# A change to a kernel

A Trainium2 kernel in raw Bass. Each change is traced through the code before it is run; then its result is given, and at the end why.

## The inputs

From the reference program:

~~~python
D_MODEL = 1024
BATCH = 1
SEQ = 256
DEPTH = 2
GRID_W = 64
CTX_LEN = 256
HEAD_DIM = 64
N_Q_HEADS = 12
N_KV_HEADS = 4
Q_PER_KV = N_Q_HEADS // N_KV_HEADS
ATTN_WIDTH = N_Q_HEADS * HEAD_DIM
KV_WIDTH = N_KV_HEADS * HEAD_DIM
N_FOURIER_GROUPS = 4
FOURIER_GROUP_DIM = 64
FOURIER_WIDTH = N_FOURIER_GROUPS * FOURIER_GROUP_DIM
MIX_WIDTH = ATTN_WIDTH + FOURIER_WIDTH
EVEN_IN_WIDTH = ATTN_WIDTH + 2 * KV_WIDTH + FOURIER_WIDTH
EVEN_SPLITS = (ATTN_WIDTH, ATTN_WIDTH + KV_WIDTH, ATTN_WIDTH + 2 * KV_WIDTH)
CONV_WIDTH = D_MODEL
CONV_K = 3
D_FF = 2816
N_EXPERTS = 8
TOP_K = 2
D_EXPERT = 3584
Q_BLOCK = 128
ROPE_THETA = 10000.0
ROPE_AXIS_DIM = HEAD_DIM // 2
NORM_EPS = 1e-6
N_EVEN = (DEPTH + 1) // 2
N_ODD = DEPTH // 2
kernel_name = 'hybrid_fourier_gqa_shortconv_moe_dit'
_drawn_inputs = setup_inputs
def setup_inputs(seed: int = 0) -> dict:
    key = jax.random.key(seed)
    ks = jax.random.split(key, 21)
    D = D_MODEL
    f32 = jnp.float32
    return {
        'x': jax.random.normal(ks[0], (BATCH, SEQ, D), f32),
        'c': jax.random.normal(ks[1], (BATCH, D), f32),
        'ctx': jax.random.normal(ks[2], (BATCH, CTX_LEN, D), f32),
        'c_ctx': jax.random.normal(ks[3], (D,), f32),
        'ada_w': _normal(ks[4], (DEPTH, D, 6 * D), D),
        'ada_b': 0.02 * jax.random.normal(ks[5], (DEPTH, 6 * D), f32),
        'norm_w': 1.0 + 0.05 * jax.random.normal(ks[6], (DEPTH, 4, D), f32),
        'e_w_in': _normal(ks[7], (N_EVEN, D, EVEN_IN_WIDTH), D),
        'e_q_gain': 1.0 + 0.05 * jax.random.normal(ks[8], (N_EVEN, HEAD_DIM), f32),
        'e_k_gain': 1.0 + 0.05 * jax.random.normal(ks[9], (N_EVEN, HEAD_DIM), f32),
        'e_w_out': _normal(ks[10], (N_EVEN, MIX_WIDTH, D), MIX_WIDTH),
        'e_ffn_gate': _normal(ks[11], (N_EVEN, D, D_FF), D),
        'e_ffn_up': _normal(ks[12], (N_EVEN, D, D_FF), D),
        'e_ffn_down': _normal(ks[13], (N_EVEN, D_FF, D), D_FF),
        'o_w_in': _normal(ks[14], (N_ODD, D, 3 * CONV_WIDTH), D),
        'o_conv_w': _normal(ks[15], (N_ODD, CONV_K, CONV_WIDTH), CONV_K),
        'o_w_out': _normal(ks[16], (N_ODD, CONV_WIDTH, D), CONV_WIDTH),
        'o_router': _normal(ks[17], (N_ODD, D, N_EXPERTS), D),
        'o_exp_gate': _normal(ks[18], (N_ODD, N_EXPERTS, D, D_EXPERT), D),
        'o_exp_up': _normal(ks[19], (N_ODD, N_EXPERTS, D, D_EXPERT), D),
        'o_exp_down': _normal(ks[20], (N_ODD, N_EXPERTS, D_EXPERT, D), D_EXPERT),
    }
def setup_inputs(seed=0):
    import zlib
    import numpy as np
    out = dict(_drawn_inputs(seed))
    spreads = {}
    factors = {'e_q_gain': 3.7, 'e_k_gain': 2.891}
    for name, (base, spread) in spreads.items():
        noise = np.random.default_rng([zlib.crc32(name.encode()), seed]).standard_normal(out[name].shape)
        drawn = base * np.exp(spread * noise) if base else spread * noise
        out[name] = jnp.asarray(drawn.astype(out[name].dtype))
    for name, factor in factors.items():
        out[name] = (out[name] * factor).astype(out[name].dtype)
    return out
~~~

## The kernel

This version passes the check below. Parts that the changes do not touch are left out, as marked.

~~~python
from contextlib import ExitStack
import numpy as np
import concourse.bass as bass
from concourse import mybir
P = 128
D = 1024
KD = D // P
SEQ = 256
TB = SEQ // P
CTX = 256
NKB = (SEQ + CTX) // P
HD = 64
NQ, NKV = 12, 4
PAIRS = NQ // 2
AW, KW, FW = NQ * HD, NKV * HD, 256
FG = 64
GRID_W = 64
D_FF = 2816
NF = D_FF // P
E = 8
DE = 3584
NFE = DE // P
EPS = 1e-6
SCALE = HD ** -0.5
RING = 7
# ... lines 26 to 40 stand in the diff
ALU = mybir.AluOpType
ACT = mybir.ActivationFunctionType
AX = mybir.AxisListType.X
ADA1_FROM = 3
def stream_order():
    order = [("mod", 0), ("mod", 2), ("win", 0), ("mod", 1), ("mod", 3), ("win", 1), ("win", 2)]
    ada0 = [("ada0", s, h) for s in range(4) for h in range(2)]
    ada1 = [("ada1", s, h) for s in range(6) for h in range(2)]
    order += ada0[:6] + [("wout", j) for j in range(2)] + ada0[6:]
    for u in range(NF // 2):
        order.append(("gu", u))
        if u >= ADA1_FROM:
            order += ada1[u - ADA1_FROM:u - ADA1_FROM + 1] if u < ADA1_FROM + 6 else []
    order += [("down", j) for j in range(-(-NF // 4))]
    for j in range(6):
        order += [("owin", j), ada1[6 + j]]
    order += [("owout", j) for j in range(2)]
    return order
ORDER = stream_order()
AT = {what: n for n, what in enumerate(ORDER)}
BASE = len(ORDER)
GU_UNITS = NFE // 2
PER_EXPERT = GU_UNITS + NFE // 4
UNITS = BASE + E * PER_EXPERT
assert len(WIDTHS) <= 8
HALF = UNIT // 2
HALVES = 2 * PER_EXPERT
HOME = [0, 1, 2, 3, 4, 5, 6, 7, 8, 9, 10, 11, 12, 13, 14, 15,
        0, 1, 2, 3, 6, 7, 8, 9, 10, 11, 12, 13, 14, 15, 4, 5,
        6, 7, 8, 9, 10, 11, 12, 13, 14, 15]
HOMES = max(HOME) + 1
STAYS = [HOME.count(h) for h in range(HOMES)]
STAY = [HOME[:p].count(HOME[p]) for p in range(HALVES)]
LAST_HOME = HOME[HALVES - 1]
BY_HALVES = [u for u in range(PER_EXPERT) if HOME[2 * u] >= 2 * RING or u in (2 * RING // 2 + 1, PER_EXPERT - 2)]
def signals(p):
    return p % 2 == 0 or p // 2 in BY_HALVES
LANDS = [sum(HOME[p] == h and signals(p) for p in range(HALVES)) for h in range(HOMES)]
LAND = [sum(HOME[q] == HOME[p] and signals(q) for q in range(p)) for p in range(HALVES)]
RETURNED = 96
assert len(HOME) == HALVES and HOME[:2 * RING] == list(range(2 * RING))
def ring_slot(home):
    return (BASE + home // 2) % RING
def base_units(s):
    return (BASE - s + RING - 1) // RING
# ... lines 86 to 92 stand in the diff
        def sb(name, shape, dt=F32):
            return ctx.enter_context(nc.sbuf_tensor(name, shape, dt))
        def sem(name):
            return ctx.enter_context(nc.semaphore(name))
        ring = sb("ring", [P, RING, UNIT])
        x = sb("x", [P, TB, D])
        hT = sb("hT", [P, KD, SEQ])
        xn = sb("xn", [P, TB, D])
        aT = sb("aT", [P, NFE * SEQ])
        hTe = sb("hTe", [P, KD, SEQ])
        wide_acc = sb("acc", [P, 8 * D])
        acc = wide_acc[:, 0:6 * D]
        gg = wide_acc[:, 6 * D:8 * D].rearrange("p (i d) -> p i d", i=2)
        vec = sb("vec", [P, V_END])
        cst = sb("cst", [P, C_END])
        silu_c = sb("silu_c", [P, KD, 2])
        ab = sb("ab", [P, 5, 2, KD])
        mods0 = sb("mods0", [P, 2, KD, 2])
        stat = sb("stat", [P, 128])
        eps = sb("eps", [P, 1])
        widths_at = sb("widths_at", [1, 1], I32)
        row_of = sb("row_of", [P, TB * 2])
        row_at = sb("row_at", [P, TB * 2], I32)
        token_at = sb("token_at", [P, 2, E], I32)
        rows_store = nc.dram_tensor("rows_store", (SEQ, D), F32).ap()
        y_store = nc.dram_tensor("y_store", (SEQ * E, D), F32).ap()
        slot_table = nc.dram_tensor("slot_table", (SEQ * E, 2), F32).ap()
        ps = ctx.enter_context(nc.psum_tensor("ps", [P, 8, BANK], F32))
# ... lines 121 to 159 left out
        before, beats = acc[:, 5632:5760], acc[:, 5760:5888]
# ... lines 161 to 195 left out
        sel_ok, gather_ps, hTe_act, hTe_dve = (
            sem(n) for n in ("sel_ok", "gather_ps", "hTe_act", "hTe_dve"))
        e_ps, e_silu, e_a, eT_ps, eT_ok, selT_ok, ye_ps, ye_act, ye_dve = (
            sem(n) for n in ("e_ps", "e_silu", "e_a", "eT_ps", "eT_ok", "selT_ok", "ye_ps", "ye_act", "ye_dve"))
# ... lines 200 to 224 left out
        def result(width, b):
            if WIDTHS.index(width) < WIDE:
# ... lines 227 to 249 left out
        def _(sp):
# ... lines 251 to 276 left out
            for p in range(HALVES):
# ... lines 278 to 280 left out
                elif home < 2 * RING:
                    sp.wait_ge(used[ring_slot(home)], base_units(ring_slot(home)))
                elif home == 2 * RING:
# ... lines 284 to 306 left out
        def _(pool):
# ... lines 308 to 328 left out
            pool.wait_ge(table_empty, 16)
            pool.memset(zeros, 0.0).then_inc(pchain, 1)
            pool.wait_ge(pchain, 4)
            pool.wait_ge(gu_ps, NF)
            pool.dma_start(y_store.rearrange("(p r) d -> p r d", p=P),
                           zeros.unsqueeze(1).to_broadcast([P, SEQ * E // P, D])).then_inc(y_zero, 16)
            pool.wait_ge(x_ok, 4 * TB)
            for i in range(2):
                pool.dma_start(gg[:, i, :], norm_w[4 + 2 * i + 1:4 + 2 * i + 2, :].to_broadcast([P, D])).then_inc(rows_in, 16)
            pool.wait_ge(red_ps, 13)
            pool.dma_start(ramp, late[:, 0:257]).then_inc(late_in, 16)
            pool.dma_start(acc[:, 5632:5888], late[:, 257:513]).then_inc(late_in, 16)
            pool.wait_ge(xn_ok, 5 * TB)
            pool.dma_start(rows_store.rearrange("(b p) d -> p b d", p=P), xn[:, :, :]).then_inc(rows_out_s, 16)
            pool.wait_ge(table_empty, 16)
            pool.wait_ge(entries_ok, 1)
            for b in range(TB):
                for j in range(2):
                    pool.indirect_dma_start(
                        out=slot_table, in_=entry[:, b, j, :], in_offset=None,
                        out_offset=bass.IndirectOffsetOnAxis(ap=row_at[:, 2 * b + j:2 * b + j + 1], axis=0),
                    ).then_inc(table_s, 16)
            pool.wait_ge(table_s, 16 * 2 * TB)
            by_slot = slot_table.rearrange("(s e) w -> s (e w)", e=E)
            def load_list(o):
                s0, n = LAYOUTS[o]
# ... lines 355 to 364 stand in the diff
            pool.wait_ge(rows_out_s, 16)
            def fetch_rows(e):
                if e == 1:
                    pool.wait_ge(rows_free, 1)
                pool.wait_ge(gather_ps, 4 * e)
                for b in range(TB):
                    pool.indirect_dma_start(
                        out=xn[:, b, :], out_offset=None, in_=rows_store,
# ... lines 373 to 379 stand in the diff
            def fetch_results(dst, j, back):
                for b in range(TB):
                    pool.indirect_dma_start(
                        out=dst[:, b, :], out_offset=None, in_=y_store,
                        in_offset=bass.IndirectOffsetOnAxis(ap=row_at[:, 2 * b + j:2 * b + j + 1], axis=0),
                    ).then_inc(back, 16)
            pool.wait_ge(gather_ps, 4 * E)
            pool.wait_ge(returned, RETURNED * E)
            fetch_results(y_sum, 0, y_back)
            pool.wait_ge(e_ps, E * GU_UNITS)
            fetch_results(y_more, 1, y_more_back)
        @block.scalar
        def _(act):
            links = [0]
            def link(ins):
                links[0] += 1
                ins.then_inc(achain, 1)
                act.wait_ge(achain, links[0])
            def rms(src, junk, st, n):
                link(act.activation(junk, src, ACT.Square, accum_out=st[0]))
                act.activation(st[1], st[0], ACT.Sqrt, bias=eps[:, 0:1], scale=1.0 / n).then_inc(root, 1)
            act.wait_ge(small_in, 32)
            act.activation(silu_c[:, :, :], vec[:, V_C:V_C + 2 * KD].rearrange("p (k v) -> p k v", v=2),
                           ACT.Silu).then_inc(silu_ok, 1)
            act.wait_ge(eps_ok, 1)
            act.wait_ge(x_in_s, 16)
# ... lines 406 to 432 left out
            for blk in range(8):
# ... lines 434 to 442 left out
                elif blk >= 6:
# ... lines 444 to 542 left out
            which = act.alloc_register("act_which")
# ... lines 544 to 548 left out
            with act.Fori(0, E) as e:
                act.reg_alu(which, widths, 7, ALU.bitwise_and)
                act.reg_alu(widths, widths, 3, ALU.logical_shift_right)
                def take_turned(u):
                    act.wait_ge(eT_ps, e * GU_UNITS + u + 1)
                    act.activation(aT_e[:, u, :, :].rearrange("p b n -> p (b n)"), ps[:, 6 + u % 2, :],
                                   ACT.Copy).then_inc(eT_ok, 1)
                def silu_units(wide):
                    for u in range(GU_UNITS):
                        act.wait_ge(e_ps, e * GU_UNITS + u + 1)
                        q = 2 * (u % 2)
                        act.activation(gated_e[:, u % 2, :, :], ps[:, q:q + 2, 0:SEQ], ACT.Silu).then_inc(e_silu, 1)
                        if u and not wide:
                            take_turned(u - 1)
                    if wide:
                        act.sem_inc(eT_ok, GU_UNITS)
                    else:
                        take_turned(GU_UNITS - 1)
                with act.If_lt(which, WIDE):
# ... lines 568 to 583 left out
                def store_blocks(width):
# ... lines 585 to 587 left out
                    for b, (s0, n) in enumerate(BLOCKS[width]):
# ... lines 589 to 595 left out
                def store_from(i):
                    blocks = BLOCKS[WIDTHS[i]]
                    later = [n for n in range(i + 1, len(WIDTHS)) if BLOCKS[WIDTHS[n]] != blocks]
                    if not later:
                        store_blocks(WIDTHS[i])
                        return
                    with act.If_lt(which, later[0]):
                        store_blocks(WIDTHS[i])
# ... lines 604 to 611 left out
        def _(dve):
# ... lines 613 to 620 left out
            def norm_rows(src, dst, st):
# ... lines 622 to 624 left out
                dve.tensor_scalar(dst, src, st[2], None, ALU.mult).then_inc(xn_ok, 1)
# ... lines 626 to 629 left out
            def shift_scale(h):
# ... lines 631 to 633 left out
                link(dve.tensor_tensor(mods0[:, :, ks, :], ps[:, 6, 0:32].rearrange("p (s k v) -> p s k v", s=2, v=2)[:, :, ks, :],
                                       b0.unsqueeze(3).to_broadcast([P, 2, KD // 2, 2]), ALU.add))
                for v in range(2):
                    dve.tensor_copy(ab[:, v, 1, ks], mods0[:, 0, ks, v])
                    last = dve.scalar_tensor_tensor(out=ab[:, v, 0, ks], in0=mods0[:, 1, ks, v], scalar=1.0,
                                                    in1=vec[:, V_G + ks.start:V_G + ks.stop], op0=ALU.add, op1=ALU.mult)
                    if v == 0:
                        link(last)
                        dve.wait_ge(raw_act, 4)
                        for k in range(ks.start, ks.stop):
                            dve.tensor_scalar(hT[:, k, :], hT[:, k, :], ab[:, 0, 0, k:k + 1], ab[:, 0, 1, k:k + 1],
                                              ALU.mult, ALU.add).then_inc(hT_dve, 1)
# ... lines 646 to 655 left out
            def ada_unit(layer, s, h, parts=range(4), cols=slice(0, D)):
# ... lines 657 to 662 left out
                for k in parts:
                    last = dve.scalar_tensor_tensor(out=dst, in0=slot(what)[:, k * D:(k + 1) * D][:, cols],
                                                    scalar=silu_c[:, 4 * h + k, 0:1], in1=dst,
                                                    op0=ALU.mult, op1=ALU.add)
# ... lines 667 to 674 left out
            def head_block(blk):
# ... lines 676 to 683 left out
                dve.tensor_reduce(hcols(0, blk), heads, AX, ALU.add).then_inc(ssum, 1)
                dve.wait_ge(qk_root, blk + 1)
                link(dve.reciprocal(hcols(2, blk), hcols(1, blk)))
                link(dve.tensor_tensor(heads, ps[:, blk, 0:nh * HD].rearrange("p (h d) -> p h d", d=HD),
                                       hcols(2, blk).unsqueeze(2).to_broadcast([P, nh, HD]), ALU.mult))
                if 2 <= blk < NKB:
                    dve.tensor_tensor(heads, heads, gain_t[:, 1, 0:1, :].to_broadcast([P, nh, HD]),
                                      ALU.mult).then_inc(head_ok, 1)
                    return
                b = blk % 2
                dve.tensor_tensor(roped[:, 0:nh * HD].rearrange("p (h d) -> p h d", d=HD), heads,
                                  rope_t[:, w, 0, b:b + 1, :].to_broadcast([P, nh, HD]), ALU.mult)
                for a in range(2):
# ... lines 697 to 699 left out
                    last = dve.tensor_tensor(to, part, tab.unsqueeze(1).to_broadcast([P, nh, 2, 16]), ALU.mult)
                link(last)
                dve.tensor_tensor(dst, roped[:, 0:nh * HD], rotated[:, 0:nh * HD], ALU.add).then_inc(head_ok, 1)
                dve.wait_ge(head_ok, blk + 1)
            dve.wait_ge(tables_in, 64)
            for w in range(2):
                for c in range(2):
                    last = dve.tensor_tensor(rope_t[:, w, c, :, :], rope_t[:, w, c, :, :],
                                             gain_t[:, w, c:c + 1, :].to_broadcast([P, TB, HD]), ALU.mult)
            link(last)
            head_block(0)
            for n, blks in enumerate([(1, 2, 3), (4, 5), (6,)]):
# ... lines 712 to 714 left out
            for n in range(TB * NQ + 6):
# ... lines 716 to 725 left out
                if 0 <= m < TB * NQ:
                    dve.wait_ge(prob, m + 1)
                    link(dve.reciprocal(att[:, 2, m:m + 1], att[:, 1, m:m + 1]))
                    dve.tensor_scalar(probs[:, m % 4, :], probs[:, m % 4, :], att[:, 2, m:m + 1], None,
                                      ALU.mult).then_inc(norm_p, 1)
# ... lines 731 to 735 left out
            def gate_half(i, bank):
                half = gg[:, i // 2, (i % 2) * BANK:(i % 2 + 1) * BANK]
                dve.tensor_tensor(half, half, ps[:, bank, :], ALU.mult).then_inc(red_ok, 1)
            def rows_out(bank):
                dve.tensor_copy(red_rows, ps[:, bank, :]).then_inc(rows_ok, 1)
            def factors(pre, bank, g):
# ... lines 742 to 745 left out
                dve.scalar_tensor_tensor(out=blocks(ab[:, pre, 0, :]), in0=src[:, 2:4, :], scalar=1.0,
                                         in1=blocks(vec[:, V_G + KD * g:V_G + KD * (g + 1)]), op0=ALU.add,
                                         op1=ALU.mult).then_inc(red_ok, 1)
# ... lines 749 to 760 left out
            def add_y(post, b):
                st = post_stat(post, b)
                for h in range(2):
                    dve.wait_ge(y_sq, 2 * (TB * post + b) + h + 1)
                    cols = slice(h * BANK, (h + 1) * BANK)
                    dve.tensor_tensor(xn[:, b, cols], y_bank(post, b)[:, h, :], gg[:, post % 2, cols], ALU.mult)
# ... lines 767 to 769 left out
                for h in range(2):
                    cols = slice(h * BANK, (h + 1) * BANK)
                    dve.scalar_tensor_tensor(out=x[:, b, cols], in0=xn[:, b, cols], scalar=st[2], in1=x[:, b, cols],
                                             op0=ALU.mult, op1=ALU.add).then_inc(x_ok, 1)
            def post_pre(post, pre, last_factors=None):
                for b in range(TB):
# ... lines 776 to 780 left out
                    for k in range(KD // 2, KD):
                        dve.tensor_scalar(hT[:, k, b * P:(b + 1) * P], ps[:, 5 + 2 * b, (k % 4) * P:(k % 4 + 1) * P],
                                          ab[:, pre, 0, k:k + 1], ab[:, pre, 1, k:k + 1], ALU.mult,
                                          ALU.add).then_inc(hT_dve, 1)
# ... lines 785 to 788 left out
            for j in range(NF):
                dve.wait_ge(silu_out, j + 1)
                dve.tensor_tensor(aT[:, j * SEQ:(j + 1) * SEQ], gated[:, j % 4, :], ps[:, j % 4, SEQ:2 * SEQ],
                                  ALU.mult).then_inc(a_ok, 1)
# ... lines 793 to 804 left out
            for j in range(KD):
                r = j % 2
                dve.wait_ge(c_out, j + 1)
                link(dve.tensor_tensor(conv_in[:, r, 1:SEQ + 1], conv_c[:, r, :], ps[:, 2 * r + 1, 0:SEQ], ALU.mult))
                link(dve.tensor_scalar(conv_s[:, r, :], conv_in[:, r, 0:SEQ], vec[:, V_CONV + j:V_CONV + j + 1],
                                       None, ALU.mult))
                for t in (1, 2):
                    c = V_CONV + KD * t + j
                    link(dve.scalar_tensor_tensor(out=conv_s[:, r, :], in0=conv_in[:, r, t:t + SEQ],
                                                  scalar=vec[:, c:c + 1], in1=conv_s[:, r, :], op0=ALU.mult,
                                                  op1=ALU.add))
                dve.tensor_tensor(aT[:, j * SEQ:(j + 1) * SEQ], conv_s[:, r, :], ps[:, 2 * r, 0:SEQ],
                                  ALU.mult).then_inc(z_ok, 1)
# ... lines 818 to 829 left out
            dve.tensor_tensor(router_s, router, ab[:, 4, 0, :].unsqueeze(2).to_broadcast([P, KD, E]), ALU.mult)
            link(dve.tensor_tensor(shift_r, router.rearrange("p k e -> p e k"),
                                   ab[:, 4, 1, :].unsqueeze(1).to_broadcast([P, E, KD]), ALU.mult))
            dve.tensor_reduce(shift_sum, shift_r, AX, ALU.add).then_inc(router_ok, 1)
# ... lines 834 to 842 left out
            for b in range(TB):
                dve.wait_ge(logit_ps, b + 1)
                last = dve.scalar_tensor_tensor(out=logit[:, b, :], in0=ps[:, 3 * b, 0:E],
                                                scalar=pre_stat(4, b)[2], in1=shift_logit, op0=ALU.mult, op1=ALU.add)
# ... lines 847 to 850 left out
            dve.tensor_tensor(duel[:, :, :, 0, :], others, selves, ALU.is_ge)
            link(dve.tensor_tensor(duel[:, :, :, 1, :], others, selves, ALU.is_gt))
            both = duel.rearrange("p b e h f -> p b (e h f)")
            link(dve.tensor_tensor(both, both, beats.unsqueeze(1).to_broadcast([P, TB, 2 * E * E]), ALU.mult))
            link(dve.tensor_reduce(rank, duel.rearrange("p b e h f -> p b e (h f)"), AX, ALU.add))
# ... lines 856 to 858 left out
            link(dve.tensor_tensor(rank, second, logit, ALU.mult))
            dve.tensor_reduce(rt[:, 1, :], rank, AX, ALU.add)
# ... lines 861 to 863 left out
            link(dve.scalar_tensor_tensor(out=slot_of, in0=ps[:, 1, 0:TB * E].rearrange("p (b e) -> p b e", b=TB),
                                          scalar=1.0, in1=chosen, op0=ALU.add, op1=ALU.mult))
# ... lines 866 to 873 left out
            link(dve.tensor_scalar(wsum, count, float(WIDTHS[0]), None, ALU.is_gt))
            for w in WIDTHS[1:-1]:
                link(dve.scalar_tensor_tensor(out=wsum, in0=count, scalar=float(w), in1=wsum, op0=ALU.is_gt, op1=ALU.add))
            link(dve.tensor_tensor(wsum, wsum, pow8, ALU.mult))
            link(dve.tensor_reduce(hstat[0:1, 1, 0:1], wsum, AX, ALU.add))
            dve.tensor_copy(widths_at[:, :], hstat[0:1, 1, 0:1]).then_inc(width_ok, 1)
            def take_gather(count):
                for k in range(KD // 2, KD):
                    if k % 2 == 0:
                        dve.wait_ge(gather_ps, count + k // 2 + 1)
                    dve.tensor_scalar(hTe[:, k, :], ps[:, k // 2, (k % 2) * SEQ:(k % 2 + 1) * SEQ],
                                      ab[:, 4, 0, k:k + 1], ab[:, 4, 1, k:k + 1], ALU.mult,
                                      ALU.add).then_inc(hTe_dve, 1)
            for k in range(KD // 2, KD):
                if k % 2 == 0:
                    dve.wait_ge(gather_ps, k // 2 + 1)
                dve.tensor_scalar(hTe[:, k, 0:P], ps[:, k // 2, (k % 2) * SEQ:(k % 2) * SEQ + P],
                                  ab[:, 4, 0, k:k + 1], ab[:, 4, 1, k:k + 1], ALU.mult, ALU.add).then_inc(hTe_dve, 1)
            dve.wait_ge(exp_out, 1)
            link(dve.tensor_scalar(rt[:, 5, :], rt[:, 4, :], 1.0, None, ALU.add))
            link(dve.reciprocal(rt[:, 6, :], rt[:, 5, :]))
            link(dve.tensor_tensor(rt[:, 7, :], rt[:, 4, :], rt[:, 6, :], ALU.mult))
            for j in range(2):
                dve.tensor_copy(entry[:, :, j, 0], token_ids)
                dve.tensor_copy(entry[:, :, j, 1], rt[:, 6 + j, :])
            link(dve.scalar_tensor_tensor(out=logit, in0=slot_of, scalar=float(E),
                                          in1=expert_ids.unsqueeze(1).to_broadcast([P, TB, E]),
                                          op0=ALU.mult, op1=ALU.add))
            link(dve.tensor_tensor(first, first, logit, ALU.mult))
            link(dve.tensor_tensor(second, second, logit, ALU.mult))
            at = row_of.rearrange("p (b j) -> p b j", j=2)
            link(dve.tensor_reduce(at[:, :, 0], first, AX, ALU.add))
            link(dve.tensor_reduce(at[:, :, 1], second, AX, ALU.add))
            dve.tensor_copy(row_at[:, :], row_of[:, :]).then_inc(entries_ok, 1)
            dve.sem_inc(ye_dve, 2)
            dve.wait_ge(y_zero, 16)
            widths, which, wide, list0, list1 = (
                dve.alloc_register(f"dve_{n}") for n in ("widths", "which", "wide", "list0", "list1"))
            dve.wait_ge(width_ok, 1)
            dve.reg_load(widths, widths_at[0:1, 0:1])
            def next_width():
# ... lines 915 to 922 stand in the diff
                dve.reg_alu(list1, list1, wide, ALU.add)
                dve.reg_alu(list1, list1, E, ALU.mult)
                dve.reg_alu(list0, list0, E - 1, ALU.add)
                dve.reg_alu(list1, list1, E - 1, ALU.add)
                dve.wait_ge(lists_in, 16 * sum(P // n for _, n in LAYOUTS))
                for b, r in enumerate((list0, list1)):
                    at = bass.ds(dve.snap(r, min_val=0, max_val=len(LAYOUTS) * E - 1), 1)
                    last = dve.tensor_scalar(selT[:, b, :], iota, slot_list[:, at, 0], slot_list[:, at, 1],
                                             ALU.is_equal, ALU.mult)
                last.then_inc(selT_ok, 1)
            with dve.Fori(0, E) as e:
                for u in range(GU_UNITS):
                    dve.wait_ge(e_silu, e * GU_UNITS + u + 1)
                    q = 2 * (u % 2)
                    dve.tensor_tensor(aT_e[:, u, :, :], gated_e[:, u % 2, :, :], ps[:, q:q + 2, SEQ:2 * SEQ],
                                      ALU.mult).then_inc(e_a, 1)
                with dve.If(e < E - 1):
                    take_gather(e * 4 + 4)
                    next_width()
                with dve.Else():
                    weigh()
                    dve.wait_ge(y_back, 16 * TB)
                    for b in range(TB):
                        last = dve.tensor_scalar(y_sum[:, b, :], y_sum[:, b, :], rt[:, 6, b:b + 1], None, ALU.mult)
                    link(last)
                    dve.wait_ge(y_more_back, 16 * TB)
                    for b in range(TB):
                        last = dve.scalar_tensor_tensor(out=y_sum[:, b, :], in0=y_more[:, b, :],
                                                        scalar=rt[:, 7, b:b + 1], in1=y_sum[:, b, :],
                                                        op0=ALU.mult, op1=ALU.add)
# ... lines 953 to 960 left out
        def _(pe):
# ... lines 962 to 1132 left out
            def turn(pre, b, before=None):
                if pre < 4:
                    pe.wait_ge(xn_ok, TB * pre + b + 1)
                else:
                    pe.wait_ge(x_ok, 2 * (TB * 2 + b) + 1)
                rows = xn if pre < 4 else x
                for k in range(KD):
                    if pre == 4 and k == KD // 2:
                        pe.wait_ge(x_ok, 2 * (TB * 2 + b) + 2)
                    last = pe.transpose(ps[:, 4 + 2 * b + k // 4, (k % 4) * P:(k % 4 + 1) * P],
                                        rows[:, b, k * P:(k + 1) * P], ident)
                    if k == 0 and before:
                        used_up(last, before)
                last.then_inc(xT_ok, 1)
# ... lines 1147 to 1149 left out
            def project(units, per_unit, nblocks, lhs, pre, inserted, lhs_ok=None):
                for b in range(TB):
# ... lines 1152 to 1167 left out
                    for k in range(nblocks - 4, nblocks):
                        unit = units[k // per_unit]
                        w = slot(unit).rearrange("p (k n) -> p k n", k=per_unit)
                        if b == 1 and k == nblocks - 2:
                            turn(pre, 0)
# ... lines 1173 to 1199 left out
            for j in range(4):
                if j == 2:
                    wait_landed(pe, ("gu", 1))
                if j == 3:
                    turn(2, 1, ("wout", 1))
# ... lines 1205 to 1242 left out
            for i in range(6):
                if i == 3:
                    turn(3, 1, ("down", -(-NF // 4) - 1))
# ... lines 1246 to 1250 left out
            for i in range(3 * KD):
# ... lines 1252 to 1259 left out
                elif i == 3:
# ... lines 1261 to 1281 left out
            for b in range(TB):
                if b == 1:
                    pe.addr_align(256, offset=0, max_nops=0)
                    stay_warm(6)
                    turn(4, 1)
# ... lines 1287 to 1312 left out
            def turn_expert(e):
                pe.wait_ge(rows_back, e * 32 + 32)
                pe.wait_ge(e_a, e * GU_UNITS + GU_UNITS)
# ... lines 1316 to 1321 left out
            def landed_of(e, i, h=0):
                p = 2 * i + h
                home = HOME[p]
                if signals(p):
                    pe.wait_ge(home_landed(home), e * (16 * LANDS[home]) + landed_earlier(home) + 16 * (LAND[p] + 1))
# ... lines 1327 to 1330 left out
            stay_warm(5)
            pe.wait_ge(xn_ok, 5 * TB)
            pe.wait_ge(sel_ok, 1)
            gather(slice(0, P))
            on_pe, program = {pe.engine}, nc.cur_bb.parent
            widths, which, pair, at = (pe.alloc_register(f"pe_{n}") for n in ("widths", "which", "pair", "expert"))
            def next_width():
                pe.reg_alu(which, widths, 7, ALU.bitwise_and)
                pe.reg_alu(pair, widths, 63, ALU.bitwise_and)
                pe.reg_alu(widths, widths, 3, ALU.logical_shift_right)
            def enter_arm(name, follows, last_name, last_work):
                tests = [(which, WIDTHS.index(follows[1]), follows)] if follows else []
                tests += [(pair, WIDTHS.index(w) + 8 * WIDTHS.index(then), ("b", w)) for w, then in COPY_FOR.items()]
                tests += [(which, i, ("a", w)) for i, w in enumerate(WIDTHS[:-1])]
                for n, (reg, value, (copy, width)) in enumerate(tests):
                    pe.br_eq(reg, value, on_true=f"arm{width}{copy}", on_false=f"{name}_not{n}")
                    nc.switch_bb(f"{name}_not{n}")
                pe.br(f"{name}_widest")
                with nc.body(last_name, parent=program, valid_engines=on_pe):
                    last_work()
                    if last_name.startswith("last64"):
                        pe.br("experts_done")
                nc.switch_bb(f"{name}_widest")
                pe.addr_align(256, offset=255, max_nops=0)
                pe.br(f"arm{WIDTHS[-1]}a")
            def is_wide(width):
                return WIDTHS.index(width) >= WIDE
# ... lines 1358 to 1363 stand in the diff
            def turn(e, width, u, tile):
                pe.wait_ge(e_a, e * GU_UNITS + u + 1)
                if u >= 2:
                    pe.wait_ge(eT_ok, e * GU_UNITS + u - 1)
                for b, (s0, n) in enumerate(BLOCKS[width]):
                    if n == 32 and u % 2 == 0:
                        continue
# ... lines 1371 to 1380 stand in the diff
                    for b, g, k in wide_steps(width):
                        if (b, g, k) == (0, 0, KD // 2):
                            landed_of(e, u, 1)
                        if u == 0 and (b, g) == (0, 0) and k >= KD // 2:
                            pe.wait_ge(hTe_dve, e * 4 + k - KD // 2 + 1)
                        c = k % 4 * 512 + g * 256 + b * P
                        w = half_at(u, k // 4)[:, c:c + P]
                        last = pe.matmul(ps[:, 2 * (u % 2) + b, g * SEQ:g * SEQ + width], w, hTe[:, k, 0:width],
                                         start=(k == 0), stop=(k == KD - 1))
                        if count < len(done):
                            half_done(last, done[count], 1)
                        elif (b, g, k) == (1, 1, KD // 2):
                            half_done(last, u, 0)
                        count += 1
                    for b, (s0, n) in enumerate([] if is_wide(width) else BLOCKS[width]):
                        tiles = P // n
                        if tiles == 4 and u % 2 == 0:
                            continue
                        bank = 2 * (u % 2) + b
                        finished = ([] if b < len(BLOCKS[width]) - 1 else [u - 1, u] if tiles == 4 else [u])
                        for k in range(KD):
                            if b == 0 and k == KD // 2:
                                landed_of(e, u, 1)
                            if u == 0 and k >= KD // 2:
                                pe.wait_ge(hTe_dve, e * 4 + k - KD // 2 + 1)
                            for r in range(tiles):
                                v = u if tiles < 4 else u - 1 + r // 2
                                w = half_at(v, k // 4)[:, k % 4 * 512:(k % 4 + 1) * 512]
                                to = ps[n * r:n * (r + 1), bank, :]
                                if tiles > 1:
                                    w = w.rearrange("p (g c n) -> p g c n", g=2, c=2)[:, :, r % 2, :]
                                    to = to.rearrange("p (g c n) -> p g c n", g=2, c=2)[:, :, 0, :]
                                last = pe.matmul(to, hTe[:, k, s0:s0 + n], w, start=(k == 0), stop=(k == KD - 1))
                                if count < len(done):
                                    half_done(last, done[count], 1)
# ... lines 1416 to 1426 stand in the diff
                blocks = list(enumerate(BLOCKS[width]))
                final = NFE // 4 - 1
                for d in range(NFE // 4):
                    landed_of(e, GU_UNITS + d)
                    pe.wait_ge(e_a if is_wide(width) else eT_ok, e * GU_UNITS + 2 * d + 2)
                    if d == final and len(blocks) * 2 - (blocks[-1][1][1] < P) < 4:
                        pe.sem_inc(ye_ps, 4 - len(blocks) * 2 + (blocks[-1][1][1] < P))
                    passes = [(b, h) for b, (s0, n) in (blocks[::-1] if d == final else blocks)
                              for h in (((1, 0) if d == final else (0, 1)) if n == P else (0,))]
                    for b, h in passes:
                        s0, n = BLOCKS[width][b]
                        tiles = P // n
                        parts = [h] if tiles == 1 else range(tiles)
                        cols = D // max(tiles, 2)
                        bank = 4 + 2 * b + h if is_wide(width) else 4 + b
                        for f in range(4):
                            if f == 2 and (b, h) == passes[0]:
                                landed_of(e, GU_UNITS + d, 1)
                            j = 4 * d + f
                            w = half_at(GU_UNITS + d, f // 2)[:, f % 2 * D:(f % 2 + 1) * D]
                            u = j // 2 if tiles < 4 else 2 * d + 1
                            c = n * (f % 2 if tiles < 4 else f)
                            a_T = aT_e[:, u, b, c:c + n]
                            if is_wide(width):
                                a_T = aT_e[:, j // 2, j % 2, s0:s0 + n]
                            for part in parts:
# ... lines 1453 to 1457 left out
                                elif f == 2 and (b, h) == passes[-1] and part == parts[0]:
                                    half_done(last, GU_UNITS + d, 0)
# ... lines 1460 to 1462 left out
                        elif (b, h) == passes[-1]:
                            half_done(last, GU_UNITS + d, 1)
                        if d == 0 and b == 0 and not is_wide(width):
                            turn(e, width, GU_UNITS - 1, n)
# ... lines 1467 to 1474 left out
                if is_wide(width):
                    pe.sem_inc(eT_ps, GU_UNITS)
            def combine(width):
# ... lines 1478 to 1480 left out
                blocks = BLOCKS[width]
                for b, (s0, n) in enumerate(blocks):
                    cols = min(D // (P // n), BANK)
                    for part in range(BANK // cols):
# ... lines 1485 to 1487 left out
                        for i in range(4):
# ... lines 1489 to 1493 left out
                            last = pe.matmul(ps[:, i, part * cols:(part + 1) * cols], selT[rows, b, t * P:(t + 1) * P],
                                             ys, start=False, stop=final)
                            if final:
                                last.then_inc(y_ps, 1)
                            elif cols < BANK:
                                last.then_inc(comb_part, 1)
            pe.wait_ge(width_ok, 1)
            pe.reg_load(widths, widths_at[0:1, 0:1])
            pe.reg_mov(at, 0)
            next_width()
            for i, width in enumerate(WIDTHS[:-1]):
                pe.br_eq(which, i, on_true=f"first{width}", on_false=f"first_not{width}")
                nc.switch_bb(f"first_not{width}")
            pe.br(f"first{WIDTHS[-1]}")
            def enter_first(width):
                with nc.body(f"first{width}", parent=program, valid_engines=on_pe):
                    if is_wide(width):
                        pe.wait_ge(sel_ok, 2)
                        pe.wait_ge(hTe_act, 4)
                        pe.wait_ge(hTe_dve, 4)
                        gather(slice(P, SEQ)).then_inc(rows_free, 1)
                        pe.wait_ge(hTe_wide, KD)
                    else:
                        pe.sem_inc(rows_free, 1)
                    if width in COPY_FOR:
                        code = WIDTHS.index(width) + 8 * WIDTHS.index(COPY_FOR[width])
# ... lines 1520 to 1526 stand in the diff
                pe.br(f"arm{WIDTHS[0]}a")
            for copy, width in ARMS:
                if (copy, width) == ("b", 96):
                    with nc.body("copies_pad", parent=program, valid_engines=on_pe):
                        pe.addr_align(256, offset=32, max_nops=0)
                        pe.br("arm96b")
                with nc.body(f"arm{width}{copy}", parent=program, valid_engines=on_pe):
                    e = pe.snap(at, min_val=0, max_val=E - 1)
                    pe.wait_ge(hTe_act, e * 4 + 4)
                    gate_up(e, width)
                    next_width()
                    down(e, width)
                    pe.reg_alu(at, at, 1, ALU.add)
                    pe.br_lt(at, E, on_true=f"after{width}{copy}", on_false=f"last{width}{copy}")
# ... lines 1541 to 1551 stand in the diff
    import concourse.bacc as bacc
    from concourse.bass_utils import run_bass_kernel_spmd
    a = {k: np.ascontiguousarray(v) for k, v in inputs.items()}
    f32 = np.float32
    stream = np.empty((UNITS, P, UNIT), f32)
    ada_w = a["ada_w"].reshape(2, KD, P, 6, D)
    cols = [h * HD + i for h in HEAD_ORDER for i in range(HD)]
    w_in = a["e_w_in"][0]
    w_in = np.concatenate([w_in[:, AW:AW + 2 * KW], w_in[:, cols], w_in[:, AW + 2 * KW:]], axis=1)
    w_out = np.concatenate([a["e_w_out"][0][cols], a["e_w_out"][0][AW:]], axis=0)
    def rows(w, j):
        return w[4 * j * P:4 * (j + 1) * P].reshape(-1, P, D).transpose(1, 0, 2).reshape(P, -1)
    def gate_up(g, u, j):
        gu = np.stack([g[:, 2 * j * P:2 * (j + 1) * P], u[:, 2 * j * P:2 * (j + 1) * P]])
        return gu.reshape(2, KD, P, 2, P)
    o_in = a["o_w_in"][0].reshape(KD, P, 3, KD, P).transpose(1, 3, 2, 0, 4).reshape(P, 6, UNIT)
    for n, (kind, *j) in enumerate(ORDER):
        if kind == "mod":
            half = ada_w[0, :, :, j[0] // 2, (j[0] % 2) * BANK:(j[0] % 2 + 1) * BANK]
            stream[n] = half.transpose(1, 0, 2).reshape(P, UNIT)
        elif kind == "win":
            stream[n] = w_in[:, BANK * j[0]:BANK * (j[0] + 1)].reshape(KD, P, BANK).transpose(1, 0, 2).reshape(P, UNIT)
        elif kind in ("ada0", "ada1"):
            layer = int(kind[3])
            s = j[0] + 2 * (layer == 0)
            stream[n] = ada_w[layer, 4 * j[1]:4 * j[1] + 4, :, s, :].transpose(1, 0, 2).reshape(P, UNIT)
        elif kind == "wout":
            stream[n] = rows(w_out, j[0])
        elif kind == "gu":
            stream[n] = gate_up(a["e_ffn_gate"][0], a["e_ffn_up"][0], j[0]).transpose(2, 3, 0, 1, 4).reshape(P, UNIT)
        elif kind == "down":
# ... lines 1583 to 1585 left out
        elif kind == "owin":
# ... lines 1587 to 1589 left out
    for e in range(E):
        for j in range(GU_UNITS):
            gu = gate_up(a["o_exp_gate"][0, e], a["o_exp_up"][0, e], j)
            stream[BASE + e * PER_EXPERT + j] = gu.transpose(2, 1, 0, 3, 4).reshape(P, UNIT)
        for j in range(NFE // 4):
            stream[BASE + e * PER_EXPERT + GU_UNITS + j] = rows(a["o_exp_down"][0, e], j)
# ... lines 1596 to 1638 left out
~~~

## The check

Each version is built for the chip and then run in the instruction-level simulator with its race detector on. The run must end, and the outputs must be finite and agree with the reference within bounds. A version can fail by a data race, a semaphore race, a deadlock, NaN or inf, wrong values, a read of memory that it has not written, or a refusal by the build. The simulator fills memory that was never written with NaN and refuses most reads of bytes that still belong to an earlier tile.

## Change 1, to the kernel above

~~~diff
--- before.py
+++ after.py
@@ -26,15 +26,15 @@
 UNIT = 4096
 BANK = 512
 PART = 256
-WIDTHS = (64, 96, 128, 144, 160, 192, 256)
-WIDE = 2
-ARMS = [("a", 64), ("a", 96), ("a", 144), ("b", 96), ("b", 64), ("a", 128), ("a", 160), ("a", 192), ("a", 256)]
+WIDTHS = (32, 64, 96, 128, 144, 160, 256)
+WIDE = 3
+ARMS = [("a", 32), ("a", 64), ("a", 96), ("a", 144), ("b", 96), ("b", 64), ("a", 128), ("a", 160), ("a", 256)]
 FOLLOWS = {ARMS[i][::-1]: ARMS[i + 1] for i in range(len(ARMS) - 1) if ARMS[i][1] in (64, 96)}
 COPY_FOR = {64: 128, 96: 64}
 TURN_AFTER = 4
-BLOCKS = {64: [(0, 64)], 96: [(0, 64), (64, 32)], 128: [(0, 128)], 144: [(0, 128), (128, 32)],
+BLOCKS = {32: [(0, 32)], 64: [(0, 64)], 96: [(0, 64), (64, 32)], 128: [(0, 128)], 144: [(0, 128), (128, 32)],
           160: [(0, 128), (128, 32)],
-          192: [(0, 128), (128, 64)], 256: [(0, 128), (128, 128)]}
+          256: [(0, 128), (128, 128)]}
 HEAD_ORDER = [h for g in range(2) for i in range(3) for h in (6 * g + i, 6 * g + 3 + i)]
 F32 = mybir.dt.float32
 I32 = mybir.dt.int32
@@ -86,7 +86,7 @@
 V_C, V_B0, V_G, V_CONV, V_ROUTER, V_END = 0, 16, 32, 64, 88, 152
 C_ID, C_ONE, C_REV, C_PICK, C_ROWS, C_POW, C_EXP, C_TOK, C_END = 0, 128, 256, 264, 266, 270, 278, 286, 288
 EMPTY = 65536.0
-LAYOUTS = [(0, 64), (0, 128), (64, 32), (128, 32), (128, 64), (128, 128)]
+LAYOUTS = [(0, 32), (0, 64), (0, 128), (64, 32), (128, 32), (128, 128)]
 def build(nc, stream, x_in, ctx_in, vecs, consts, rope, dft, gains, ada_b, norm_w, late, out):
     ctx = ExitStack()
     with ctx:
@@ -355,10 +355,10 @@
                 for r in range(P // n):
                     pool.dma_start(slot_list[n * r:n * (r + 1), o * E:(o + 1) * E, :].rearrange("p e w -> p (e w)"),
                                    by_slot[s0:s0 + n, :]).then_inc(lists_in, 16)
-            load_list(1)
+            load_list(2)
             load_list(5)
             pool.wait_ge(lists_in, 32)
-            for b, o in enumerate((1, 5)):
+            for b, o in enumerate((2, 5)):
                 last = pool.tensor_copy(token_at[:, b, :], slot_list[:, o * E:(o + 1) * E, 0])
             last.then_inc(token_at_ok, 1)
             pool.wait_ge(token_at_ok, 1)
@@ -373,7 +373,7 @@
                         in_offset=bass.IndirectOffsetOnAxis(ap=token_at[:, b, e:e + 1], axis=0),
                         bounds_check=SEQ - 1, oob_is_err=False).then_inc(rows_back, 16)
             fetch_rows(1)
-            for o in (0, 2, 3, 4):
+            for o in (0, 1, 3, 4):
                 load_list(o)
             for e in range(2, E):
                 fetch_rows(e)
@@ -915,8 +915,10 @@
                 dve.reg_alu(widths, widths, 3, ALU.logical_shift_right)
             def weigh():
                 dve.reg_alu(which, widths, 7, ALU.bitwise_and)
+                dve.reg_alu(list0, which, WIDTHS.index(64), ALU.is_ge)
                 dve.reg_alu(wide, which, WIDE, ALU.is_ge)
-                dve.reg_alu(list0, wide, E, ALU.mult)
+                dve.reg_alu(list0, list0, wide, ALU.add)
+                dve.reg_alu(list0, list0, E, ALU.mult)
                 dve.reg_alu(wide, which, WIDTHS.index(160), ALU.is_ge)
                 dve.reg_alu(list1, which, wide, ALU.subtract)
                 dve.reg_alu(wide, which, WIDE, ALU.is_lt)
@@ -1358,6 +1360,8 @@
             def wide_steps(width):
                 return [(b, g, k) for b in range(2) for g in range(2) for k in range(KD)] if is_wide(width) else []
             def done_before(width, u):
+                if width == 32 and u < GU_UNITS:
+                    return [u - 3, u - 2] if u % 2 and u >= 3 else []
                 if not is_wide(width) and any(n == 32 for _, n in BLOCKS[width]):
                     return [] if u % 2 else [u - 2, u - 1] if u else []
                 return [u - 1] if u else []
@@ -1371,10 +1375,13 @@
                     for c in range(0, P, tile):
                         last = pe.matmul(ps[c:c + tile, 6 + u % 2, b * 256:b * 256 + P],
                                          aT_e[:, u, b, c:c + tile], ident, start=True, stop=True)
-                last.then_inc(eT_ps, 1)
+                last.then_inc(eT_ps, 2 if width == 32 else 1)
             def gate_up(e, width):
                 for u in range(GU_UNITS):
                     landed_of(e, u)
+                    if width == 32 and u % 2 == 0:
+                        landed_of(e, u, 1)
+                        continue
                     if u >= 2:
                         pe.wait_ge(e_a, e * GU_UNITS + u - 1)
                     done, count = done_before(width, u), 0
@@ -1416,11 +1423,14 @@
                                 elif k == KD // 2 and r < len(finished):
                                     half_done(last, finished[r], 0)
                                 count += 1
-                    last.then_inc(e_ps, 1)
+                    last.then_inc(e_ps, 2 if width == 32 else 1)
                     if u == 1:
                         pe.wait_ge(ye_act, e * 2 + 2)
                         pe.wait_ge(ye_dve, e * 2 + 2)
-                    if u and not is_wide(width):
+                    if width == 32:
+                        if u >= 3:
+                            turn(e, width, u - 2, 32)
+                    elif u and not is_wide(width):
                         turn(e, width, u - 1, BLOCKS[width][-1 if u % 2 else 0][1])
             def down(e, width):
                 done, count = done_before(width, GU_UNITS), 0
@@ -1520,7 +1530,7 @@
                         pe.br_eq(pair, code, on_true=f"arm{width}b", on_false=f"first{width}_copy_a")
                         nc.switch_bb(f"first{width}_copy_a")
                     pe.br(f"arm{width}a")
-            for width in (96, 64):
+            for width in (96, 64, 32):
                 enter_first(width)
             with nc.body("first_pad", parent=program, valid_engines=on_pe):
                 pe.addr_align(256, offset=0, max_nops=0)
@@ -1541,11 +1551,11 @@
                     nc.switch_bb(f"after{width}{copy}")
                     enter_arm(f"after{width}{copy}", FOLLOWS.get((width, copy)), f"last{width}{copy}",
                               (lambda: combine(width)) if width == 64 else (lambda: pe.br(f"last{width}")))
-            for width in WIDTHS[1:]:
+            for width in [w for w in WIDTHS if w != 64]:
                 with nc.body(f"last{width}", parent=program, valid_engines=on_pe):
                     combine(width)
                     pe.br("experts_done")
-            for width in WIDTHS[2:]:
+            for width in WIDTHS[WIDE:]:
                 enter_first(width)
             nc.switch_bb("experts_done", parent=program)
 def kernel(**inputs):
~~~

### Trace

1. The hunks in order.
- `WIDTHS` gains 32 and loses 192; `WIDE = 3`; `ARMS` and `BLOCKS` follow.
- `LAYOUTS` gains `(0, 32)` and loses `(128, 64)`; it still has six entries.
- Pool `load_list` indices shift (`slot_list`, `token_at`, `lists_in`).
- `weigh` computes `list0` differently.
- `done_before` gets a width 32 case (`half_done` releases).
- `turn` increments `eT_ps` by 2 for width 32.
- `gate_up` skips even `u`, increments `e_ps` by 2 and turns `u - 2` (banks 0 to 3, 6, 7).
- `first32` and `last32` bodies are added.

2. Does any expert take width 32? `which` counts the thresholds of `WIDTHS[:-1]` that `count` exceeds, so index 0 means `count <= 32`. There are 512 assignments over 8 experts, mean 64. Every token's logits carry the same `shift_logit` term, so the loads are uneven. An expert with at most 32 tokens is likely, though the input values are not printed.

3. Lists. The old `load_list(1)` was `(0, 128)`, now index 2; index 5 is still `(128, 128)`. The remainder is `(0, 1, 3, 4)`. DMA count is 4+2+1+4+4+1 = 16, and the wait `16 * sum(P // n for _, n in LAYOUTS)` = 256 follows the table. All six layouts get written.

4. `weigh`. `list0` is (which ≥ 1) + (which ≥ 3): 0 for width 32, 1 for 64 and 96, 2 for wide. These are `(0,32)`, `(0,64)`, `(0,128)`, as required. `list1` is which − (which ≥ 5) + (which < 3). Width 96 gives 3, `(64,32)`. Width 144 gives 4, width 160 gives 4, width 256 gives 5. Widths 32, 64 and 128 have one block, and their values 1, 2, 3 are in range.

5. Arms. `FOLLOWS` keeps (64,a)→(a,96), (96,a)→(a,144), (96,b)→(b,64), (64,b)→(a,128). `first` bodies cover 96, 64, 32 and `WIDTHS[3:]`; `last` bodies cover all but 64. `enter_arm` ends in `pe.br(f"last{width}")` for 32, and `last32` is now defined.

6. Width 32 `gate_up` at e = 0. Only odd `u` issues matmuls, with `tiles = 4`, `bank = 2 * (u % 2) + 0 = 2`, `v = u - 1 + r // 2`. The output is `to[:, :, 0, :]`, columns 0:128 and 256:384 of bank 2. `e_ps` reaches 2 after u = 1, 4 after u = 3, 14 after u = 13, equal to `GU_UNITS`.

7. Scalar side. `silu_units` is unchanged: u = 0 waits `e_ps >= 1` and reads `ps[:, 0:2, 0:SEQ]`; u = 1 waits `e_ps >= 2` and reads banks 2 and 3. Banks 0, 1 and 3 are not written by this arm; they hold the gather results (`ps[:, k // 2, ...]`), which are finite. `e_ps` steps 0, 2, 4, so the wait for 1 is met by one increment only, that of u = 1. All increments come from PE matmuls, which end in program order as the Trainium skill's "TensorE: Matmul & The Clock Gate" states.

8. Is bank 2 overwritten while read? At u = 3 PE waits `e_a >= u - 1 = 2`, the DVE product of u = 1, which read banks 2 and 3 after `e_silu >= 2`. That closes it through u = 13, which waits for 12.

9. Deadlock through the turns? ACT order: silu0, silu1, `take_turned(0)` (`eT_ps >= 1`), silu2, `take_turned(1)`. PE at u = 3 needs `e_a >= 2`, which needs only silu1. It then issues `turn(1)`, waiting `e_a >= 2`, and raises `eT_ps` to 2. ACT takes 0, runs silu2 (`e_ps >= 3`, it is 4), takes 1, runs silu3, and blocks in `take_turned(2)` on `eT_ps >= 3`. PE at u = 5 needs `e_a >= 4`, available. `turn(3)` waits `eT_ok >= 2`, available, and raises `eT_ps` to 4. At u = 13 `turn(11)` gives 12; `down` issues `turn(13)` after d = 0, giving 14. `down` at d = 0 needs `eT_ok >= 2`. No cycle appears.

10. Bank 7. Every turn has odd `u`, so writes go to `6 + u % 2 = 7`. `turn(u)` waits `eT_ok >= u - 1`, which includes `take_turned(u - 2)`, the previous reader of bank 7. The read is ordered before the write. Bank 6 is only read: `take_turned(0)` copies it whole into `aT_e[:, 0]`; earlier phases wrote banks `4 + 2 * b + k // 4`, so it holds data.

11. Writes into `aT_e`. Two engines write `aT_e[:, u]`: DVE's product, then ACT's `take_turned(u)`. For odd `u`, `take_turned(u)` waits `eT_ps >= u + 1`, set by `turn(u)`, which waited `e_a >= u + 1`. That orders ACT after DVE.

12. The even case. `take_turned(0)` waits `eT_ps >= 1`, met by `turn(1)`, which waited `e_a >= 2`. That count includes DVE's writes for u = 0 and u = 1. `take_turned(2)` is released by `turn(3)`, after `e_a >= 4`; `take_turned(12)` by `turn(13)`, after `e_a >= 14`. This ordering is stronger than needed.

13. `gated_e` reuse. silu2 writes slot 0, which DVE read at u = 0. silu2 waits `e_ps >= 3`, set by u = 3's matmuls after `e_a >= 2`. silu3 writes slot 1, read by DVE at u = 1, covered by the same wait. Closed by `pe.wait_ge(e_a, e * GU_UNITS + u - 1)`.

14. ACT against DVE on one bank. silu u+2 and DVE's product u share banks; step 13 orders them. Silu u precedes product u through `e_silu`.

15. Banks 0 and 1 against the next gather. `turn_expert` waits `e_a >= e * GU_UNITS + GU_UNITS`, after all reads of those banks.

16. First matmul of the arm. At u = 1, bank 2 still holds gather output for k = 4, 5, which `take_gather` reads on DVE. The guard is `if u == 0 and k >= KD // 2: pe.wait_ge(hTe_dve, ...)`. For width 32, u = 0 executes `continue` before that loop, so these waits are never issued. The arm's only entry wait is `hTe_act >= e * 4 + 4`, and the `e_a` wait applies only for `u >= 2`. `landed_of` waits concern weight DMAs.

17. Following it. PE at u = 1 reads `hTe[:, k, 0:32]` for k = 4 to 7, which DVE writes with `.then_inc(hTe_dve, 1)`, and from k = 0 it writes bank 2, which DVE reads for k = 4, 5. No printed wait orders PE after those DVE instructions. `first32` only does `pe.sem_inc(rows_free, 1)`; the `hTe_dve` wait there is in the wide branch. The `ye_dve` wait comes after u = 1's matmuls. The Trainium skill's "PSUM — Partial Sum Buffer" warns that two engines on one bank and quadrant collide. Width 96 kept the wait through its 64-block at u = 0.

18. `done_before(32, u)` releases 0,1 at u = 3 through 10,11 at u = 13; at `GU_UNITS` it falls through to [12, 13]. `half_done` and parts of `down`, `combine` and `store_blocks` are left out.

19. Weighing. Counts and indices close. The dropped `hTe_dve` waits leave PE's access to `hTe[:, 4:8]` and bank 2 unordered against DVE whenever an expert has at most 32 tokens. If no expert does, the arm never runs and a pass is possible. The forecast is a data race at u = 1 of the first width 32 expert.

Verdict before the run: it fails with a data race (chance of passing: 27 in 100).

### Result

The version failed with a data race.

~~~text
PsumBankConflict: PSUM bank conflict (core 0): PE WRITE(ps) and the earlier DVE READ(ps) both use PSUM bank 2, partitions 0-31, and nothing orders them: the earlier instruction is DVE instruction #425 and engine PE is only synchronized with DVE instructions through #423.
Prior Instruction I-2245 : DVE TensorScalarPtr out=[dt.float32@hTe_set+1280:[[2048, 128], [1, 128]]] in=[dt.float32@ps_set+1280:[[4096, 128], [1, 128]], dt.float32@ab_set+69:[[80, 128], [1, 1]], dt.float32@ab_set+77:[[80, 128], [1, 1]]] op0=AluOpType.mult reverse0=False op1=AluOpType.add reverse1=False apply_transpose=False is_tensor_scalar_addr=False is_scalar_tensor_tensor=False is_tensor_tensor_scan=False negate_second_output=False  update:S[hTe_dve]++1
Current Instruction I-4179 :  PE Matmult wait:S[landed6]>=R[PE_tmp_4175] out=[dt.float32@ps_set+1024:[[4096, 32], [256, 2], [1, 128]]] in=[dt.float32@ring_set+20480:[[28672, 128], [256, 2], [1, 128]], dt.float32@hTe_set:[[2048, 128], [1, 32]]] start_tensor_calc=True stop_tensor_calc=False tile_size=(128, 32) tile_position=(0, 0) 
~~~

## Trying a fix

Step 16 found this fault: DVE #425, reading bank 2 for `hTe` block k = 5 (offset 1280), lies beyond #423, PE's last ordered point. The repair waits for `hTe_dve` at `e * 4 + 4` before k = 0, since only moving the per-k wait to u = 1 leaves bank 2 exposed.

~~~diff
--- before.py
+++ after.py
@@ -1382,4 +1382,6 @@
                     if width == 32 and u % 2 == 0:
                         landed_of(e, u, 1)
+                        if u == 0:
+                            pe.wait_ge(hTe_dve, e * 4 + 4)
                         continue
                     if u >= 2:
~~~

The wait precedes every matmul of the width 32 arm, so all four DVE reads of banks 2 and 3 and writes of `hTe[:, 4:8]` come first. Those DVE steps need only gathers PE has already issued, so no cycle arises, and no count changes. The remaining risk is a fault hidden until now in the left-out lines of `down`, `combine` or `store_blocks`, which first meet a block of 32 at b = 0. A pass is more likely than not. Chance of passing: 71 in 100.

The patched version passed the check.

The pass bears out the cause and the placing of the wait; no chip ran the patched version. It cures the fault and keeps the width 32 arm whole. Bank 2 alone needs `e * 4 + 2` before k = 0. Waiting for `e * 4 + 4` also gives up the overlap of the matmuls of k = 0 to 5 with DVE's work on k = 6 and 7. No other printed place needs mending.

## Why change 1 failed

Before the change, the narrow path's waits under `u == 0` had all been issued, the last at k = 7, before any matmul of `u = 1`. They protected both the bank and the operand. The rule is in the Trainium skill's "PSUM — Partial Sum Buffer": guard PSUM by bank and quadrant with a semaphore.

A chip is exposed too (not run): overlap raises `PSUM_COLLISION` with wrong reads, or the gather data is overwritten before DVE reads it.

The trace in hindsight. Steps 16 and 17 decided it, by the real cause.

Step 16 says "which `take_gather` reads on DVE". That holds for experts 1 to 7. For the reported pair the reader is the loop writing `hTe[:, k, 0:P]` for expert 0: I-2245 moves 128 columns, `take_gather` moves 256.

The doubt of steps 2 and 19 is settled: the width 32 arm runs. The second hazard of step 17, PE's reads of `hTe`, is absent from the patched version.

Step 7's "finite" rested on the left-out `gather`. Its "hold the gather results" is too wide for expert 0: by its argument, `gather(slice(0, P))` fills only the 128 columns per block that the DVE loop reads, and the other columns that ACT reads in `ps[:, 0:2, 0:SEQ]` hold what earlier phases left. Step 18's releases rested on the left-out `half_done`. The patched version's pass showed no fault in either.

To carry over. When a new case skips loop trips with `continue`, list every wait guarded by the skipped index, such as `u == 0`. Check that in the first trip that still runs each write to PSUM is ordered after the other engine's earlier reads and writes in that bank and quadrant, and each read of an operand after the write that makes it.
